# Moving the stick-breaking value-cache page loads of the decode batch from the SP DMA queue to the ACT queue, inside the attention plan

A Trainium2 kernel in raw Bass, reviewed for correctness before it was run.

## The reference

~~~python
import jax
import jax.numpy as jnp
from jax import lax
import numpy as np
D_MODEL = 1024
BATCH = 1
SEQ = 512
DEPTH = 2
DEC_BATCH = 8
DEC_SEQ = 1
PAST_LEN = 1024
PAGE_SIZE = 128
HEAD_DIM = 64
ROT_DIM = HEAD_DIM // 4
ROPE_THETA = 500000.0
NSA_HEADS = 8
NSA_GROUPS = 2
NSA_HPG = NSA_HEADS // NSA_GROUPS
CMP_STRIDE = 16
CMP_BLOCK = 2 * CMP_STRIDE
SEL_BLOCK = 64
TOP_N = 16
WINDOW = 512
SB_HEADS = 4
FOX_HEADS = 4
FORGET_BIAS_INIT = 3.0
Q_BLOCK = 128
NSA_W = NSA_HEADS * HEAD_DIM
NSA_KV_W = NSA_GROUPS * HEAD_DIM
SB_W = SB_HEADS * HEAD_DIM
FOX_W = FOX_HEADS * HEAD_DIM
N_IN = NSA_W + 6 * NSA_KV_W + 3 * NSA_HEADS + 3 * SB_W + 3 * FOX_W + FOX_HEADS + 3 * D_MODEL
D_FF = ((8 * D_MODEL + 3 * 256 - 1) // (3 * 256)) * 256
SEL_FORCE_SCORE = 1.0e4
NEG_INF = -1.0e30
RMS_EPS = 1e-6
kernel_name = 'nsa_stickbreak_fox_hybrid_step'
def rmsnorm(x, g):
    xf = x.astype(jnp.float32)
    y = xf * lax.rsqrt(jnp.mean(xf * xf, axis=-1, keepdims=True) + RMS_EPS)
    return (y * g.astype(jnp.float32)).astype(x.dtype)
def rope(x, pos):
    half = ROT_DIM // 2
    inv = ROPE_THETA ** (-jnp.arange(half, dtype=jnp.float32) / half)
    ang = pos.astype(jnp.float32)[:, None] * inv[None, :]
    cos = jnp.cos(ang)[:, None, :]
    sin = jnp.sin(ang)[:, None, :]
    xr = x[..., :ROT_DIM].astype(jnp.float32)
    x1, x2 = xr[..., :half], xr[..., half:]
    rot = jnp.concatenate([x1 * cos - x2 * sin, x2 * cos + x1 * sin], axis=-1)
    return jnp.concatenate([rot.astype(x.dtype), x[..., ROT_DIM:]], axis=-1)
def masked_softmax(s, mask):
    s = jnp.where(mask, s.astype(jnp.float32), NEG_INF)
    e = jnp.where(mask, jnp.exp(s - jnp.max(s, axis=-1, keepdims=True)), 0.0)
    return e / jnp.maximum(jnp.sum(e, axis=-1, keepdims=True), 1e-30)
def pad_rows(a, length):
    return jnp.pad(a, [(0, 0), (0, length - a.shape[1])] + [(0, 0)] * (a.ndim - 2))
def compress(k, pos_emb, w):
    B, L, G, dh = k.shape
    ch = k.reshape(B, L // CMP_STRIDE, CMP_STRIDE, G, dh)
    blocks = jnp.concatenate([ch[:, :-1], ch[:, 1:]], axis=2) + pos_emb[None, None, :, None, :]
    return jnp.einsum('bnlgd,lde->bnge', blocks, w.reshape(CMP_BLOCK, HEAD_DIM, HEAD_DIM))
def sel_blocks(kv):
    B, L = kv.shape[:2]
    return kv.reshape(B, L // SEL_BLOCK, SEL_BLOCK, 2, NSA_GROUPS, HEAD_DIM).transpose(0, 4, 1, 2, 3, 5)
def project(h, pos, w_in, b_forget):
    B, T, _ = h.shape
    p = jnp.einsum('btd,dn->btn', h, w_in)
    sizes = (NSA_W, 2 * NSA_KV_W, 2 * NSA_KV_W, 2 * NSA_KV_W, 3 * NSA_HEADS,
             3 * SB_W, 3 * FOX_W, FOX_HEADS, 3 * D_MODEL)
    parts, start = [], 0
    for s in sizes:
        parts.append(p[..., start:start + s])
        start += s
    pq, pcmp, psel, pwin, pgate, psb, pfox, pf, pmerge = parts
    q_a = rope(pq.reshape(B, T, NSA_HEADS, HEAD_DIM), pos)
    def kv_rot(a):
        a = a.reshape(B, T, 2, NSA_GROUPS, HEAD_DIM)
        return jnp.stack([rope(a[:, :, 0], pos), a[:, :, 1]], axis=2)
    kv_cmp, kv_sel, kv_win = kv_rot(pcmp), kv_rot(psel), kv_rot(pwin)
    g_a = jax.nn.sigmoid(pgate.astype(jnp.float32)).reshape(B, T, NSA_HEADS, 3)
    qkv_b = psb.reshape(B, T, 3, SB_HEADS, HEAD_DIM)
    qkv_c = pfox.reshape(B, T, 3, FOX_HEADS, HEAD_DIM)
    logf = jax.nn.log_sigmoid(pf.astype(jnp.float32) + b_forget.astype(jnp.float32))
    g_m = jax.nn.sigmoid(pmerge.astype(jnp.float32)).reshape(B, T, 3, D_MODEL)
    return q_a, kv_cmp, kv_sel, kv_win, g_a, qkv_b, qkv_c, logf, g_m
def nsa_attend(q, pos_q, gates, ck, cv, kvb, k_win, v_win, pos_win):
    B, T = q.shape[:2]
    scale = HEAD_DIM ** -0.5
    qg = q.reshape(B, T, NSA_GROUPS, NSA_HPG, HEAD_DIM)
    n_cmp = ck.shape[1]
    c_end = jnp.arange(n_cmp, dtype=jnp.int32) * CMP_STRIDE + (CMP_BLOCK - 1)
    c_mask = c_end[None, :] <= pos_q[:, None]
    p_c = masked_softmax(jnp.einsum('btghd,bngd->bghtn', qg, ck).astype(jnp.float32) * scale, c_mask)
    o_c = jnp.einsum('bghtn,bngd->btghd', p_c, cv.astype(jnp.float32))
    p_grp = jnp.sum(p_c, axis=2)
    chunk = (jnp.pad(p_grp, ((0, 0), (0, 0), (0, 0), (1, 0)))
             + jnp.pad(p_grp, ((0, 0), (0, 0), (0, 0), (0, 1))))
    n_sel = kvb.shape[2]
    imp = chunk.reshape(B, NSA_GROUPS, T, n_sel, SEL_BLOCK // CMP_STRIDE).sum(-1)
    blk = jnp.arange(n_sel, dtype=jnp.int32)[None, :]
    cur = (pos_q // SEL_BLOCK)[:, None]
    valid = blk * SEL_BLOCK <= pos_q[:, None]
    forced = (blk == 0) | (blk == cur) | (blk == cur - 1)
    score = jnp.where(valid, jnp.where(forced, SEL_FORCE_SCORE, imp), -1.0)
    n_top = min(TOP_N, n_sel)
    _, idx = lax.top_k(score, n_top)
    bi = jnp.arange(B)[:, None, None, None]
    gi = jnp.arange(NSA_GROUPS)[None, :, None, None]
    kv_g = kvb[bi, gi, idx]
    n_key = n_top * SEL_BLOCK
    k_s = kv_g[..., 0, :].reshape(B, NSA_GROUPS, T, n_key, HEAD_DIM)
    v_s = kv_g[..., 1, :].reshape(B, NSA_GROUPS, T, n_key, HEAD_DIM)
    kpos = (idx[..., None] * SEL_BLOCK + jnp.arange(SEL_BLOCK, dtype=jnp.int32)).reshape(B, NSA_GROUPS, T, n_key)
    s_mask = (kpos <= pos_q[None, None, :, None])[:, :, None]
    p_s = masked_softmax(jnp.einsum('btghd,bgtkd->bghtk', qg, k_s).astype(jnp.float32) * scale, s_mask)
    o_s = jnp.einsum('bghtk,bgtkd->btghd', p_s, v_s.astype(jnp.float32))
    w_mask = ((pos_win[None, :] <= pos_q[:, None]) & (pos_q[:, None] - pos_win[None, :] <= WINDOW)
              & (pos_win[None, :] >= 0))
    p_w = masked_softmax(jnp.einsum('btghd,bsgd->bghts', qg, k_win).astype(jnp.float32) * scale, w_mask)
    o_w = jnp.einsum('bghts,bsgd->btghd', p_w, v_win.astype(jnp.float32))
    g = gates.reshape(B, T, NSA_GROUPS, NSA_HPG, 3)
    o = g[..., 0:1] * o_c + g[..., 1:2] * o_s + g[..., 2:3] * o_w
    return o.reshape(B, T, NSA_W).astype(q.dtype)
def stick_breaking(q, k, v, pos_q, pos_k):
    B, T = q.shape[:2]
    z = jnp.einsum('bthd,bshd->bhts', q, k).astype(jnp.float32) * (HEAD_DIM ** -0.5)
    mask = pos_k[None, :] < pos_q[:, None]
    log_keep = jnp.where(mask, jax.nn.log_sigmoid(-z), 0.0)
    after = lax.cumsum(log_keep, axis=3, reverse=True) - log_keep
    w = jnp.where(mask, jnp.exp(jax.nn.log_sigmoid(z) + after), 0.0)
    o = jnp.einsum('bhts,bshd->bthd', w, v.astype(jnp.float32))
    return o.reshape(B, T, SB_W).astype(q.dtype)
def forgetting_attn(q, k, v, cum_q, cum_k, pos_q, pos_k):
    B, T = q.shape[:2]
    s = (jnp.einsum('bthd,bshd->bhts', q, k).astype(jnp.float32) * (HEAD_DIM ** -0.5)
         + jnp.swapaxes(cum_q, 1, 2)[:, :, :, None] - jnp.swapaxes(cum_k, 1, 2)[:, :, None, :])
    mask = pos_k[None, :] <= pos_q[:, None]
    p = masked_softmax(s, mask)
    o = jnp.einsum('bhts,bshd->bthd', p, v.astype(jnp.float32))
    return o.reshape(B, T, FOX_W).astype(q.dtype)
def merge_branches(o_a, o_b, o_c, g_m, w_up_nsa, w_up_sb, w_up_fox, w_out):
    u = (g_m[:, :, 0] * jnp.einsum('btc,cd->btd', o_a, w_up_nsa)
         + g_m[:, :, 1] * jnp.einsum('btc,cd->btd', o_b, w_up_sb)
         + g_m[:, :, 2] * jnp.einsum('btc,cd->btd', o_c, w_up_fox))
    return jnp.einsum('btd,de->bte', u.astype(w_out.dtype), w_out)
def swiglu(h, w_gate, w_up, w_down):
    return jnp.einsum('btf,fd->btd', jax.nn.silu(jnp.einsum('btd,df->btf', h, w_gate))
                      * jnp.einsum('btd,df->btf', h, w_up), w_down)
def prompt_mixers(h, w_in, b_forget, cmp_pos, w_cmp_k, w_cmp_v):
    B, S, _ = h.shape
    pos = jnp.arange(S, dtype=jnp.int32)
    q_a, kv_cmp, kv_sel, kv_win, g_a, qkv_b, qkv_c, logf, g_m = project(h, pos, w_in, b_forget)
    l_pad = -(-S // SEL_BLOCK) * SEL_BLOCK
    kv_cmp_p = pad_rows(kv_cmp, l_pad)
    ck = compress(kv_cmp_p[:, :, 0], cmp_pos, w_cmp_k)
    cv = compress(kv_cmp_p[:, :, 1], cmp_pos, w_cmp_v)
    kvb = sel_blocks(pad_rows(kv_sel, l_pad))
    win_pad = jnp.pad(kv_win, ((0, 0), (WINDOW, 0), (0, 0), (0, 0), (0, 0)))
    q_b, k_b, v_b = qkv_b[:, :, 0], qkv_b[:, :, 1], qkv_b[:, :, 2]
    q_c, k_c, v_c = qkv_c[:, :, 0], qkv_c[:, :, 1], qkv_c[:, :, 2]
    cum = lax.cumsum(logf, axis=1)
    def block(i):
        q0 = i * Q_BLOCK
        pos_q = q0 + jnp.arange(Q_BLOCK, dtype=jnp.int32)
        rows = lambda a: lax.dynamic_slice_in_dim(a, q0, Q_BLOCK, axis=1)
        wkv = lax.dynamic_slice_in_dim(win_pad, q0, WINDOW + Q_BLOCK, axis=1)
        pos_w = q0 - WINDOW + jnp.arange(WINDOW + Q_BLOCK, dtype=jnp.int32)
        o_a = nsa_attend(rows(q_a), pos_q, rows(g_a), ck, cv, kvb, wkv[:, :, 0], wkv[:, :, 1], pos_w)
        o_b = stick_breaking(rows(q_b), k_b, v_b, pos_q, pos)
        o_c = forgetting_attn(rows(q_c), k_c, v_c, rows(cum), cum, pos_q, pos)
        return o_a, o_b, o_c
    o_a, o_b, o_c = lax.map(block, jnp.arange(S // Q_BLOCK, dtype=jnp.int32))
    unblock = lambda o: jnp.swapaxes(o, 0, 1).reshape(B, S, o.shape[-1])
    win_keep = min(WINDOW, S)
    states = (kv_cmp, kv_sel, qkv_b[:, :, 1:], qkv_c[:, :, 1:], logf, kv_win[:, S - win_keep:])
    return unblock(o_a), unblock(o_b), unblock(o_c), g_m, states
def sample_mixers(h, c_cmp, c_sel, c_sb, c_fox, c_logf, s_win, page_table,
                  w_in, b_forget, cmp_pos, w_cmp_k, w_cmp_v):
    Bd, T, _ = h.shape
    pos = PAST_LEN + jnp.arange(T, dtype=jnp.int32)
    q_a, kv_cmp, kv_sel, kv_win, g_a, qkv_b, qkv_c, logf, g_m = project(h, pos, w_in, b_forget)
    def past(pool):
        g = pool[page_table]
        return g.reshape((Bd, g.shape[1] * g.shape[2]) + pool.shape[2:])
    L = PAST_LEN + T
    l_pad = -(-L // SEL_BLOCK) * SEL_BLOCK
    all_cmp = pad_rows(jnp.concatenate([past(c_cmp), kv_cmp], axis=1), l_pad)
    ck = compress(all_cmp[:, :, 0], cmp_pos, w_cmp_k)
    cv = compress(all_cmp[:, :, 1], cmp_pos, w_cmp_v)
    kvb = sel_blocks(pad_rows(jnp.concatenate([past(c_sel), kv_sel], axis=1), l_pad))
    wb = s_win.shape[1]
    win_all = jnp.concatenate([s_win, kv_win], axis=1)
    pos_w = PAST_LEN - wb + jnp.arange(wb + T, dtype=jnp.int32)
    o_a = nsa_attend(q_a, pos, g_a, ck, cv, kvb, win_all[:, :, 0], win_all[:, :, 1], pos_w)
    pos_k = jnp.arange(L, dtype=jnp.int32)
    sb_all = jnp.concatenate([past(c_sb), qkv_b[:, :, 1:]], axis=1)
    o_b = stick_breaking(qkv_b[:, :, 0], sb_all[:, :, 0], sb_all[:, :, 1], pos, pos_k)
    fox_all = jnp.concatenate([past(c_fox), qkv_c[:, :, 1:]], axis=1)
    cum = lax.cumsum(jnp.concatenate([past(c_logf).astype(jnp.float32), logf], axis=1), axis=1)
    o_c = forgetting_attn(qkv_c[:, :, 0], fox_all[:, :, 0], fox_all[:, :, 1], cum[:, PAST_LEN:], cum, pos, pos_k)
    states = (kv_cmp, kv_sel, qkv_b[:, :, 1:], qkv_c[:, :, 1:], logf, win_all[:, T:])
    return o_a, o_b, o_c, g_m, states
def setup_inputs(seed: int = 0) -> dict:
    key = jax.random.key(seed)
    ks = jax.random.split(key, 32)
    n_pages = PAST_LEN // PAGE_SIZE
    n_pool = (DEC_BATCH * n_pages * 5) // 4
    win_buf = min(WINDOW, PAST_LEN)
    nrm = lambda k, shape, s: jax.random.normal(k, shape, jnp.float32) * s
    page_table = jax.random.permutation(ks[8], n_pool)[:DEC_BATCH * n_pages].reshape(DEC_BATCH, n_pages).astype(jnp.int32)
    return {
        'x_prompt': nrm(ks[0], (BATCH, SEQ, D_MODEL), 1.0),
        'x_sample': nrm(ks[1], (DEC_BATCH, DEC_SEQ, D_MODEL), 1.0),
        'cache_nsa_cmp_kv': nrm(ks[2], (DEPTH, n_pool, PAGE_SIZE, 2, NSA_GROUPS, HEAD_DIM), 1.0),
        'cache_nsa_sel_kv': nrm(ks[3], (DEPTH, n_pool, PAGE_SIZE, 2, NSA_GROUPS, HEAD_DIM), 1.0),
        'cache_sb_kv': nrm(ks[4], (DEPTH, n_pool, PAGE_SIZE, 2, SB_HEADS, HEAD_DIM), 1.0),
        'cache_fox_kv': nrm(ks[5], (DEPTH, n_pool, PAGE_SIZE, 2, FOX_HEADS, HEAD_DIM), 1.0),
        'cache_fox_logf': jax.nn.log_sigmoid(FORGET_BIAS_INIT + nrm(ks[6], (DEPTH, n_pool, PAGE_SIZE, FOX_HEADS), 1.0)),
        'state_nsa_win_kv': nrm(ks[7], (DEPTH, DEC_BATCH, win_buf, 2, NSA_GROUPS, HEAD_DIM), 1.0),
        'page_table': page_table,
        'norm_mix_g': 1.0 + nrm(ks[9], (DEPTH, D_MODEL), 0.02),
        'norm_ffn_g': 1.0 + nrm(ks[10], (DEPTH, D_MODEL), 0.02),
        'norm_final_g': 1.0 + nrm(ks[11], (D_MODEL,), 0.02),
        'w_in': nrm(ks[12], (DEPTH, D_MODEL, N_IN), D_MODEL ** -0.5),
        'b_forget': FORGET_BIAS_INIT + nrm(ks[13], (DEPTH, FOX_HEADS), 0.1),
        'cmp_pos': nrm(ks[14], (DEPTH, CMP_BLOCK, HEAD_DIM), 0.1),
        'w_cmp_k': nrm(ks[15], (DEPTH, CMP_BLOCK * HEAD_DIM, HEAD_DIM), (CMP_BLOCK * HEAD_DIM) ** -0.5),
        'w_cmp_v': nrm(ks[16], (DEPTH, CMP_BLOCK * HEAD_DIM, HEAD_DIM), (CMP_BLOCK * HEAD_DIM) ** -0.5),
        'w_up_nsa': nrm(ks[17], (DEPTH, NSA_W, D_MODEL), NSA_W ** -0.5),
        'w_up_sb': nrm(ks[18], (DEPTH, SB_W, D_MODEL), SB_W ** -0.5),
        'w_up_fox': nrm(ks[19], (DEPTH, FOX_W, D_MODEL), FOX_W ** -0.5),
        'w_out': nrm(ks[20], (DEPTH, D_MODEL, D_MODEL), D_MODEL ** -0.5),
        'w_ffn_gate': nrm(ks[21], (DEPTH, D_MODEL, D_FF), D_MODEL ** -0.5),
        'w_ffn_up': nrm(ks[22], (DEPTH, D_MODEL, D_FF), D_MODEL ** -0.5),
        'w_ffn_down': nrm(ks[23], (DEPTH, D_FF, D_MODEL), D_FF ** -0.5),
    }
def reference(x_prompt, x_sample, cache_nsa_cmp_kv, cache_nsa_sel_kv, cache_sb_kv, cache_fox_kv,
              cache_fox_logf, state_nsa_win_kv, page_table, norm_mix_g, norm_ffn_g, norm_final_g,
              w_in, b_forget, cmp_pos, w_cmp_k, w_cmp_v, w_up_nsa, w_up_sb, w_up_fox, w_out,
              w_ffn_gate, w_ffn_up, w_ffn_down):
    xp, xs = x_prompt, x_sample
    p_states, s_states = [], []
    for l in range(DEPTH):
        hp = rmsnorm(xp, norm_mix_g[l])
        a_p, b_p, c_p, gm_p, st_p = prompt_mixers(hp, w_in[l], b_forget[l], cmp_pos[l], w_cmp_k[l], w_cmp_v[l])
        xp = xp + merge_branches(a_p, b_p, c_p, gm_p, w_up_nsa[l], w_up_sb[l], w_up_fox[l], w_out[l])
        hs = rmsnorm(xs, norm_mix_g[l])
        a_s, b_s, c_s, gm_s, st_s = sample_mixers(
            hs, cache_nsa_cmp_kv[l], cache_nsa_sel_kv[l], cache_sb_kv[l], cache_fox_kv[l],
            cache_fox_logf[l], state_nsa_win_kv[l], page_table,
            w_in[l], b_forget[l], cmp_pos[l], w_cmp_k[l], w_cmp_v[l])
        xs = xs + merge_branches(a_s, b_s, c_s, gm_s, w_up_nsa[l], w_up_sb[l], w_up_fox[l], w_out[l])
        xp = xp + swiglu(rmsnorm(xp, norm_ffn_g[l]), w_ffn_gate[l], w_ffn_up[l], w_ffn_down[l])
        xs = xs + swiglu(rmsnorm(xs, norm_ffn_g[l]), w_ffn_gate[l], w_ffn_up[l], w_ffn_down[l])
        p_states.append(st_p)
        s_states.append(st_s)
    y_prompt = rmsnorm(xp, norm_final_g)
    y_sample = rmsnorm(xs, norm_final_g)
    stk = lambda sts, i: jnp.stack([st[i] for st in sts], axis=0)
    return (y_prompt, y_sample,
            stk(p_states, 0), stk(p_states, 1), stk(p_states, 2), stk(p_states, 3), stk(p_states, 4), stk(p_states, 5),
            stk(s_states, 0), stk(s_states, 1), stk(s_states, 2), stk(s_states, 3), stk(s_states, 4), stk(s_states, 5))
_drawn_inputs = setup_inputs
def setup_inputs(seed=0):
    import zlib
    import numpy as np
    out = dict(_drawn_inputs(seed))
    spreads = {}
    factors = {'norm_ffn_g': 2.902, 'norm_final_g': 2.828}
    for name, (base, spread) in spreads.items():
        noise = np.random.default_rng([zlib.crc32(name.encode()), seed]).standard_normal(out[name].shape)
        drawn = base * np.exp(spread * noise) if base else spread * noise
        out[name] = jnp.asarray(drawn.astype(out[name].dtype))
    for name, factor in factors.items():
        out[name] = (out[name] * factor).astype(out[name].dtype)
    return out
~~~

## The kernel before

This version passed the check below.

Parts that the change does not touch are left out, as marked.

~~~python
import concourse.bass as bass
from concourse import mybir
from contextlib import ExitStack
import numpy as np
P = 128
D = 1024
KD = D // P
SEQ, NS = 512, 8
T = SEQ + NS
H2 = T // 2
TT = SEQ // P
DEPTH = 2
PAST, PAGE = 1024, 128
NPG = PAST // PAGE
NPOOL = NS * NPG * 5 // 4
DH = 64
G = 2
STRIDE, CBLK = 16, 32
NCP = SEQ // STRIDE - 1
NCS = PAST // STRIDE - 1
NBLK = PAST // 64
WIN = 512
DFF = 2816
NF = DFF // P
N_IN = 5916
NEG = -1.0e30
EPS = 1e-6
SCALE = DH ** -0.5
CMPK, CMPV, SELK, SELV, WINK, WINV, SBQ, SBK, SBV, FXQ, FXK, FXV = 4, 5, 6, 7, 8, 9, 10, 12, 14, 16, 18, 20
NT = 22
QTILES = (0, 1, 2, 3, SBQ, SBQ + 1, FXQ, FXQ + 1)
ROPE = (0, 1, 2, 3, CMPK, SELK, WINK)
NAT = (CMPK, CMPV, SELK, SELV, WINK, WINV, SBK, SBK + 1, SBV, SBV + 1, FXK, FXK + 1, FXV, FXV + 1)
EARLY, LATE = NAT.index(SBK) + 1, NAT.index(FXK + 1) + 1
STORED = (("cmp", 0, 2), ("sel", 2, 2), ("win", 4, 2), ("sb", 6, 4), ("fox", 10, 4))
NATV = (SELV, WINV, SBV, SBV + 1, FXV, FXV + 1)
NATK = tuple(t for t in NAT if t not in NATV)
# ... lines 38 to 44 left out
NCONST = _c
NKEEP = CONST["mcausal"][0]
CHUNKS = ([("in", c) for c in range(6)] + [("cmp", 0)]
# ... lines 48 to 50 left out
RING = 3
NCH = len(CHUNKS)
assert NCH % RING == 0
UNITS = ([("cmp", b, h) for b in range(NS) for h in range(2)] + [("selk", b + 4 * i, 0) for b in range(4) for i in range(2)]
# ... lines 55 to 57 left out
NU = len(UNITS)
USLOTS, OWN_SLOTS = 8, 6
NKU = UNITS.index(("selv", 0, 0))
KSTEPS = {"cmp": 2, "selk": 2, "wink": 1, "fxk": 2, "sbk": 2}
UT = (4, 5, 6, 7, 12, 13, 14, 15)
NMG, NOUT = 6, 2
NG = 2 * (NMG + NOUT) + NF
ACT_CHAIN, DVE_CHAIN = 12, 84
PAIRS = [("nsa", t) for t in range(4)] + [("fox", 0), ("fox", 1)]
SOFT = [(p, br) for p in range(4) for br in ("cmp", "sel", "win")] + [(4, "fox"), (5, "fox")]
ITEMS = [(u, i) for u in range(len(SOFT)) for i in range(TT)]
# ... lines 69 to 71 left out
MOVED_A, MOVED_D = ([sum(not joint(m) or m % 2 == d for m in range(n)) for n in range(len(ITEMS) + 1)] for d in range(2))
STEPS = ([(("selk", b, 0), ("selk", b + 4, 0), j) for b in range(4) for j in range(2)]
         + [(("wink", b, 0), ("wink", b + 4, 0), 0) for b in range(4)]
         + [(("fxk", b, h), ("sbk", b, h), j) for b in range(NS) for h in range(2) for j in range(2)])
SEL_END, WIN_END, NSTEP = 7, 11, len(STEPS)
TURNS = []
# ... lines 78 to 84 left out
TURN_OF = {t: n for n, t in enumerate(TURNS)}
BEHIND = CHUNKS.index(("mg", 0, 0))
CMPT = 4 * NS
HALVES = ([(2 * n + c, h, name, k) for n in range(4)
# ... lines 89 to 104 left out
SQUARES = (Squares(0), Squares(1))
# ... lines 106 to 149 left out
PLAN = in_order()
UPS = [p[1:] for p in PLAN if p[0] == "up"]
UP_BANK = [2 if n >= 7 and n % 2 else 7 for n in range(len(UPS))]
STEP_OF = {t: (i, s) for i, (a, b, j) in enumerate(STEPS) for s, t in enumerate(((a, j), (b, j)))}
BANK_OF = [5 if u[0] == "sbk" else 4 for u, j in TURNS]
FREED_BY = [max([m for m in range(n) if BANK_OF[m] == BANK_OF[n]], default=-1) for n in range(len(TURNS))]
# ... lines 156 to 183 left out
def build(nc, A, out):
    f32, bf16, i32 = mybir.dt.float32, mybir.dt.bfloat16, mybir.dt.int32
    ALU, ACT, AX = mybir.AluOpType, mybir.ActivationFunctionType, mybir.AxisListType
    PER = layer_counts()
    ctx = ExitStack()
    with ctx:
        def sb(name, shape, dt=f32):
            return ctx.enter_context(nc.sbuf_tensor(name, shape, dt))
        xT = sb("xT", [P, KD, T])
        hT = sb("hT", [P, KD, T])
        PT = sb("PT", [P, NT, T])
        ring = sb("ring", [P, RING, 4096])
        ARENA = 6500
# ... lines 197 to 221 left out
        LF = sb("LF", [P, NPG, NS, 4])
# ... lines 223 to 235 left out
        ps = ctx.enter_context(nc.psum_tensor("ps", [P, 8, 512], f32))
# ... lines 237 to 249 left out
        KC = arena[:, 0:4 * 8 * 162].rearrange("p (v g m n) -> p v g m n", v=2, g=G, m=8)
        W_OWN, W_POS = 2 * PAST // STRIDE, (2 * PAST + SEQ) // STRIDE
        cvT = ar(5184, 2, NCS)
        WC = [ring[:, 0, 1024 * j:1024 * (j + 1)].rearrange("p (m e) -> p m e", m=STRIDE) for j in range(2)]
# ... lines 254 to 257 left out
        Z = [ps[:, b:b + 3, :].rearrange("p b c -> p (b c)") for b in (0, 4)]
        ZSET = (0, 0, 0, 1)
# ... lines 260 to 263 left out
        ZS = arena[64:96, 0:1024]
        LFP = ar(4880, 512)[0:NS * NPG]
        KT = [ar(5396, 2, 512), ar(2320, 2, 512)]
        dg = ar(4372, 3, 64)[0:64]
        DM, pcT, t17 = ar(4564, 160)[0:NS], ar(4724, 64)[0:64], ar(4788, 4, 20)[0:64]
        UP = ar(0, 12, T)
        FT = ar(0, 7, H2)
        WS = [units[:, :, :].rearrange("p a b -> p (a b)")[:, 2048 * i:2048 * (i + 1)].rearrange("p (s k n) -> p s k n", s=4, k=KD // 2)
              for i in range(2)]
        allunits, allvnat = (units[:, :, :].rearrange("p a b -> p (a b)"), vnat[:, :, :, :].rearrange("p a b c -> p (a b c)"))
        MG = allvnat[:, 0:8 * H2].rearrange("p (q f t) -> p q f t", q=2, f=2)
        NK = NF // 2
# ... lines 276 to 280 left out
        DS = [space[:, 1408 * i:1408 * (i + 1)].rearrange("p (k n) -> p k n", k=NK) for space in (U0, H0) for i in range(2)]
# ... lines 282 to 291 left out
        BT = three(arena[:, 2080:2080 + 12 * H2], quarter(1))
        MT, OT_ = three(allunits, quarter(1)), three(hT[:, :, :].rearrange("p a b -> p (a b)"), merged(1))
        MS = [[(allunits[:, 3120 + 512 * i:3632 + 512 * i] if i < 5 else allvnat[:, 8 * H2:8 * H2 + 512]).rearrange("p (k n) -> p k n", k=4)
               for i in range(3 * q, 3 * q + 3)] for q in range(2)]
        def C(name, rows=P):
            a, n = CONST[name]
            return cst[0:rows, a:a + n]
# ... lines 299 to 305 left out
        for name in list(PER) + ["x_in", "const_in", "const_ok", "xt_ps", "xt_in", "y_ps", "y_ev", "y_dma", "win_dma", "pg_in",
                                 "post_ps", "dve_chain", "act_chain", "init_z"] \
                + [f"w{i}" for i in range(RING)] + [f"u{i}" for i in range(USLOTS)]:
            sems[name] = ctx.enter_context(nc.semaphore(name))
        VALUE_SEM = {"selv": "v_sel", "winv": "v_sel", "fxv": "v_fox", "sbv": "v_sb"}
        CREDIT = {name: PER[name] for name in ("p_6", "p_4", "v_sel", "v_fox", "v_sb", "r_2", "r_d")}
        BASE = {"x_upd": KD}
        regs = {}
        def in_layers(eng, l):
            if "layer" not in regs.setdefault(eng.engine, {}):
                regs[eng.engine].update(layer=eng.alloc_register("layer"), value=eng.alloc_register("wait_value"))
            eng.reg_mov(regs[eng.engine]["layer"], l)
            return Layer(0)
# ... lines 319 to 360 left out
        def weights_in(eng, l, ch):
            n = CHUNKS.index(ch)
            eng.wait_ge(sems[f"w{n % RING}"], count(eng, l, w_per[n % RING], w_at[n]))
            return ring[:, n % RING, :]
        def unit_slot(n):
            i = n % USLOTS
            return units[:, i, :] if i < OWN_SLOTS else ring[:, BEHIND % RING, 2048 + 1024 * (i - OWN_SLOTS):3072 + 1024 * (i - OWN_SLOTS)]
        def unit_in(eng, l, u):
            n = UNITS.index(u)
            eng.wait_ge(sems[f"u{n % USLOTS}"], count(eng, l, u_per[n % USLOTS], u_at[n]))
            return unit_slot(n)
        def turned_weights(n, hh):
# ... lines 373 to 385 left out
        def _(sp):
# ... lines 387 to 390 left out
            dma(cst[:, P:NKEEP], A["consts"][:, P:NKEEP]).then_inc(sems["const_in"], 16)
            dma(pgt[:, :], A["page_table"].rearrange("(a b) n -> a (b n)", a=1)).then_inc(sems["pg_in"], 16)
            def load_chunk(l, n):
                ch = CHUNKS[n]
# ... lines 395 to 402 left out
                def put(at, k, cols, src):
                    dma(slot[:, at:at + k * cols].rearrange("p (k n) -> p k n", k=k), src).then_inc(sem, 16)
                if ch == ("in", 0):
                    put(0, KD, 512, w_in[:, :, 0:512])
                elif ch == ("in", 2):
                    v = slot.rearrange("p (k n) -> p k n", k=KD)
                    dma(v[:, :, 0:280], w_in[:, :, 1024:1304]).then_inc(sem, 16)
                    dma(v[:, :, 280:284], w_in[:, :, 2840:2844]).then_inc(sem, 16)
                elif ch[0] == "in":
                    c0 = (0, 512, 1024, 1304, 1816, 2328)[ch[1]]
# ... lines 413 to 419 left out
                elif ch[0] == "up":
                    cs = slice(ch[1] * 512, ch[1] * 512 + 512)
                    for g in range(G):
                        dst = slot[g * DH:(g + 1) * DH, 0:2048].rearrange("d (t n) -> d t n", t=4)
                        src = A["w_up_nsa"][l].rearrange("(g t d) n -> g d t n", g=G, t=4)[g][:, :, cs]
                        dma(dst, src).then_inc(sem, 16)
                    dst = slot[:, 2048:3072].rearrange("p (k n) -> p k n", k=2)
                    dma(dst, A["w_up_sb"][l].rearrange("(k p) n -> p k n", p=P)[:, :, cs]).then_inc(sem, 16)
                    dst = slot[:, 3072:4096].rearrange("p (k n) -> p k n", k=2)
                    dma(dst, A["w_up_fox"][l].rearrange("(k p) n -> p k n", p=P)[:, :, cs]).then_inc(sem, 16)
                elif ch[0] == "out":
                    put(0, KD, 512, A["w_out"][l].rearrange("(k p) n -> p k n", p=P)[:, :, ch[1] * 512:ch[1] * 512 + 512])
# ... lines 432 to 434 left out
                else:
                    put(0, NF // 2, 256, A["w_ffn_down"][l].rearrange("(h k p) n -> h p k n", h=2, p=P)[ch[2]][:, :, ch[1] * 256:ch[1] * 256 + 256])
            page_regs = [sp.alloc_register(f"pages{i}") for i in range(NS * NPG // 2)]
            page_reg = sp.alloc_register("page")
            held = set()
            def load_unit(l, n):
                kind, b, h = UNITS[n]
                m = n - USLOTS
                src = unit_read[m] if m >= 0 else unit_read[last_in[n % USLOTS]]
                slot, sem = unit_slot(n), sems[f"u{n % USLOTS}"]
                def page(i):
                    (sp.reg_div if i % 2 else sp.reg_mod)(page_reg, page_regs[i // 2], NPOOL)
                    return sp.snap(page_reg, min_val=0, max_val=NPOOL - 1)
                def pages_known(first, n):
                    for k in range(first // 2, (first + n) // 2):
                        if k not in held:
                            held.add(k)
                            sp.reg_load(page_regs[k], pgt[0:1, 2 * k:2 * k + 1])
                            sp.reg_load(page_reg, pgt[0:1, 2 * k + 1:2 * k + 2])
                            sp.reg_mul(page_reg, page_reg, NPOOL)
                            sp.reg_add(page_regs[k], page_regs[k], page_reg)
                def rows(name):
                    a = A[name]
                    spec = "l n r t h d -> (l n) r (t h d)" if len(a.shape) == 6 else "l n r h -> (l n) (r h)"
                    return a.rearrange(spec)
                def free():
                    if OWN_SLOTS <= n < USLOTS:
                        sp.wait_ge(sems["proj_ps"], at(sp, "proj_ps", Layer(0), NT))
                    sp.wait_ge(sems[src[0]], at(sp, src[0], Layer(0 if m >= 0 else -1), src[1]))
                if kind == "fxk" and h == 1:
                    first = page(b * NPG)
                    if b == 0:
                        sp.wait_ge(sems["cvs_ps"], at(sp, "cvs_ps", Layer(0), 2))
                    for i in range(b * NPG, (b + 1) * NPG):
                        pg = page(i) if i > b * NPG else first
                        dma(LFP[i:i + 1, :], rows("cache_fox_logf")[bass.ds(l * NPOOL + pg, 1)]).then_inc(sems["lf_in"], 16)
                if kind in ("wink", "winv"):
                    c0 = 0 if kind == "wink" else P
                    free()
                    w = A["state_nsa_win_kv"].rearrange("l b (j p) t h d -> (l b) p j (t h d)", p=P)
                    dma(slot[:, 0:512].rearrange("p (j c) -> p j c", j=4), w[l * NS + b][:, :, c0:c0 + P]).then_inc(sem, 16)
                else:
                    name, c0, cols = {"cmp": ("cache_nsa_cmp_kv", 0, 256), "selk": ("cache_nsa_sel_kv", 0, 128),
                                      "selv": ("cache_nsa_sel_kv", 128, 128), "fxk": ("cache_fox_kv", 0, 256),
                                      "fxv": ("cache_fox_kv", 256, 256), "sbk": ("cache_sb_kv", 0, 256),
                                      "sbv": ("cache_sb_kv", 256, 256)}[kind]
                    k = 1024 // cols
                    pages_known(b * NPG + h * k, k)
                    first = page(b * NPG + h * k)
                    free()
                    for j in range(k):
                        pg = page(b * NPG + h * k + j) if j else first
                        if kind == "cmp":
                            dma(slot[j % 2 * DH:(j % 2 + 1) * DH, j // 2 * 512:(j // 2 + 1) * 512],
                                rows(name)[l * NPOOL + pg].rearrange("(r a) c -> r (a c)", a=2)).then_inc(sem, 16)
                            continue
                        dma(slot[:, j * cols:(j + 1) * cols], rows(name)[l * NPOOL + pg][:, c0:c0 + cols]).then_inc(sem, 16)
            with sp.Fori(0, DEPTH) as l:
                in_layers(sp, l)
                for n in range(RING + 3):
                    load_chunk(l, n)
                    if n == RING:
                        dma(out["s_win"].rearrange("l b r t h d -> (l b) r (t h d)")[bass.ds(l * NS, NS), 0:WIN - 1],
                            A["state_nsa_win_kv"].rearrange("l b r t h d -> (l b) r (t h d)")[bass.ds(l * NS, NS), 1:WIN]).then_inc(sems["win_dma"], 16)
                sp.wait_ge(sems["pg_in"], 16)
                for n in range(OWN_SLOTS):
                    load_unit(l, n)
                for n in range(RING + 3, BEHIND):
                    load_chunk(l, n)
                for n in range(OWN_SLOTS, NU):
                    load_unit(l, n)
                for n in range(BEHIND, NCH):
                    load_chunk(l, n)
            sp.wait_ge(sems["win_dma"], 16 * DEPTH)
        @block.tensor
        def _(pe):
            mm = nc.tensor.matmul
            def tp(o, i, n):
                return nc.tensor.transpose(o, i, ident[0:n, 0:n])
            for name in ("p_6", "p_4", "v_sel", "v_fox", "v_sb"):
                pe.sem_inc(sems[name], PER[name])
            pe.wait_ge(sems["x_in"], 16 * 3)
            for k in range(KD):
                if k >= 2:
                    pe.wait_ge(sems["x_upd"], k - 1)
                    if k % 2:
                        pe.wait_ge(sems["r_d"], k // 2)
                for t in range(TT):
                    tp(ps[:, 2 * (k % 2), t * P:(t + 1) * P], xnat[:, t, k * P:(k + 1) * P], P)
                tp(ps[:, 2 * (k % 2) + 1, 0:NS], xnat[0:NS, TT, k * P:(k + 1) * P], NS).then_inc(sems["xt_ps"], 1)
            pe.wait_ge(sems["const_in"], 16 * 9)
            for i in range(DEPTH):
                tp(ps[:, 4, i * STRIDE:(i + 1) * STRIDE], posn[:, i, :], STRIDE)
            tp(ps[:, 4, DEPTH * STRIDE:DEPTH * STRIDE + (2 * DEPTH + 1) * KD], scales, (2 * DEPTH + 1) * KD).then_inc(sems["post_ps"], 1)
            OT = [[0, 1, 2, 3], [SBQ, SBQ + 1], [FXQ, FXQ + 1]]
            def total(l, w, h):
# ... lines 531 to 534 left out
                mm(ps[:, bank, 0:H2], C("ones")[:, 0:P], sq[:, sums.place[sums.last[h]]], start=False, stop=True).then_inc(sems["sum_ps"], 1)
            def tile(b, pairs, before=lambda k: None):
                n = len(pairs)
                for k, (w, a) in enumerate(pairs):
# ... lines 539 to 547 left out
            def project(l):
                def post(i):
                    pe.wait_ge(sems["proj_ev"], at(pe, "proj_ev", l, i + 1))
                    if i in ROPE:
                        r = ROPE.index(i)
                        if r >= 1:
                            pe.wait_ge(sems["rope_done"], at(pe, "rope_done", l, r))
# ... lines 555 to 558 left out
                def nat(i):
                    if i not in NAT:
                        return
                    n = NAT.index(i)
                    if i in ROPE:
                        pe.wait_ge(sems["rope_done"], at(pe, "rope_done", l, ROPE.index(i) + 1))
                    if n >= 2:
                        pe.wait_ge(sems["nat_ev"], at(pe, "nat_ev", l, n - 1))
# ... lines 567 to 569 left out
                for i in range(NT):
# ... lines 571 to 590 left out
                    if i == WINV:
                        pe.wait_ge(sems["rope_done"], at(pe, "rope_done", l, ROPE.index(WINK)))
                        for t in range(TT):
                            for k in range(KD):
# ... lines 595 to 724 left out
            ZO = (0, 512, 1024, 896)
# ... lines 726 to 763 left out
            def up(l, br, c, h):
# ... lines 765 to 775 left out
                last.then_inc(sems["up_ps"], 1)
            def sc(l, part):
                if part == 0:
                    for b in range(NS):
# ... lines 780 to 842 left out
            def news(l, c):
# ... lines 844 to 863 left out
                last.then_inc(sems["snew"], 1)
            def zs(l, part):
                if part == 1:
                    pe.wait_ge(sems["s_ev"], at(pe, "s_ev", l, 4))
# ... lines 868 to 871 left out
                elif part == 2:
# ... lines 873 to 876 left out
                    last.then_inc(sems["zc_ps"], 1)
            def value_s(l, b, h):
                sk = dict(stop=True, skip_group_check=True)
                if (b, h) == (0, 0):
# ... lines 881 to 903 left out
                fox.then_inc(sems["v_fox"], 1)
                stick.then_inc(sems["v_sb"], 1)
                sel.then_inc(sems["v_sel"], 1)
            def attend(l):
# ... lines 908 to 915 left out
            def so(l):
# ... lines 917 to 926 left out
                last.then_inc(sems["so_ps"], 1)
            def seven(l, g, w1, w2, ws, base, x, t, free, between=lambda part: None):
                def product(bank, w, a, first=False):
                    for k in range(KD // 2):
# ... lines 931 to 967 left out
            def merge(l):
# ... lines 969 to 1005 left out
                for hf in range(2):
# ... lines 1007 to 1018 left out
                    seven(l, 2 * (NMG + hf), w1, w2, [[MS[q][0], MS[q][1], w1[q][:, :, P:2 * P], MS[q][2]] for q in range(2)], 4, merged, OT_, free,
                          lambda part: total(l, 1, 0) if hf and part == "last" else None)
            def ffn(l):
                lo, hi = slice(0, P), slice(P, 2 * P)
                for j in range(NF // 2):
# ... lines 1024 to 1036 left out
                    seven(l, 2 * (NMG + NOUT + j), w1, w2, ws, 8, quarter, BT, free,
                          lambda part: total(l, 1, 1) if j == 0 and part == "first" else None)
                a, b, d, e, f = 6, 7, 2, 3, 4
                def long(bank, w, x, first=True, amid=lambda k: None):
                    for k in range(NK):
                        amid(k)
                        last = mm(ps[:, bank, 0:H2], w[:, k, :], x[k] if x is D2 else x[:, k, :], start=first and k == 0, stop=True, skip_group_check=True)
                    return last
                for n in range(4):
# ... lines 1046 to 1048 left out
                    w1, w2 = (weights_in(pe, l, ("down", n, h))[:, 0:NK * 256].rearrange("p (k n) -> p k n", k=NK) if not h else
                              ring[:, CHUNKS.index(("down", n, h)) % RING, 0:NK * 256].rearrange("p (k n) -> p k n", k=NK) for h in range(2))
                    got("r_7", n)
                    if n == 0:
# ... lines 1053 to 1074 left out
                    if n:
                        pe.wait_ge(sems["x_upd"], at(pe, "x_upd", l, KD + 2 * n))
                    long(f, w2[:, :, hi], D4, True, lambda k: total(l.next, 0, 1) if n == 3 and k == 5 else None).then_inc(sems["p_4"], 1)
            total(0, 0, 1)
            with pe.Fori(0, DEPTH) as i:
# ... lines 1080 to 1082 left out
                attend(l)
                merge(l)
                ffn(l)
            total(DEPTH, 0, 0)
            for k in range(KD):
                pe.wait_ge(sems["h_ready"], at(pe, "h_ready", DEPTH, KD + k + 1))
                if k >= 2:
                    pe.wait_ge(sems["y_ev"], k - 1)
                for t in range(TT):
                    tp(ps[:, 2 + 2 * (k % 2), t * P:(t + 1) * P], hT[:, k, t * P:(t + 1) * P], P)
                tp(ps[0:NS, 3 + 2 * (k % 2), 0:P], hT[:, k, SEQ:T], P).then_inc(sems["y_ps"], 1)
        @block.scalar
        def _(act):
            fn = nc.scalar.activation
            dma = act.dma_start
            for j, g in enumerate([A[n][i] for i in range(DEPTH) for n in ("norm_mix_g", "norm_ffn_g")] + [A["norm_final_g"]]):
                dma(scales[j * KD:(j + 1) * KD], g.rearrange("(k p) -> k p", p=P)).then_inc(sems["const_in"], 16)
            dma(posn[:, :, :], A["cmp_pos"].rearrange("l (m a) d -> m l (a d)", a=2)).then_inc(sems["const_in"], 16)
            dma(hT[:, :, :].rearrange("p a b -> p (a b)")[:, 0:NCONST - NKEEP], A["consts"][:, NKEEP:NCONST]).then_inc(sems["const_in"], 16)
            dma(bfb[:, :, :], A["b_forget"].rearrange("l h -> (l h)").partition_broadcast(P)).then_inc(sems["const_in"], 16)
            act.wait_ge(sems["const_ok"], 1)
            def norm(l, w):
                sums = SQUARES[w]
                fn(root[:, :], epsb[:, :], ACT.Sqrt)
                def square(e):
                    t, h, name, n = HALVES[w][e]
                    act.wait_ge(sems[name], at(act, name, l, n) if w else count(act, l, PER[name], n))
                    if e in sums.before:
                        act.wait_ge(sems["sq_used"], at(act, "sq_used", l, 12 * w + sums.nth[sums.before[e]]))
                    fn(sq[:, sums.place[e]] if e in sums.place else sqsum[:, h], xT[:, t, h * H2:(h + 1) * H2], ACT.Square).then_inc(sems["sq_ready"], 1)
                def take_root(n, h):
                    act.wait_ge(sems["sum_ps"], at(act, "sum_ps", l, 2 * w + n))
                    fn(rs[:, h], ps[:, 6 * w + h, 0:H2], ACT.Sqrt, bias=epsb[:, 0:1], scale=1.0 / D).then_inc(sems["rs_ready"], 1)
                for e in range(15):
                    square(e)
                take_root(1, 0 if w else 1)
                square(15)
                take_root(2, 1 if w else 0)
            def project(l):
                rows = lambda a: a.rearrange("p (t c) -> p t c", t=TT)
                names = {CMPK: ("cmp", 0), CMPV: ("cmp", P), SELK: ("sel", 0), SELV: ("sel", P), WINK: ("win", 0), WINV: ("win", P),
                         SBK: ("sb", 0), SBK + 1: ("sb", P), SBV: ("sb", 256), SBV + 1: ("sb", 256 + P),
                         FXK: ("fox", 0), FXK + 1: ("fox", P), FXV: ("fox", 256), FXV + 1: ("fox", 256 + P)}
                def store(n):
                    t = NAT[n]
                    act.wait_ge(sems["nat_ev"], at(act, "nat_ev", l, n + 1))
                    src = vnat[:, NATV.index(t), :, :] if t in NATV else rows(knat[:, NATK.index(t), :])
                    name, c0 = names[t]
                    dst = out["p_" + name].rearrange("l a (t p) k h d -> (l a) p t (k h d)", p=P)[dl[0]][:, :, c0:c0 + P]
                    act.dma_start(dst, src).then_inc(sems["early_dma" if n < EARLY else "key_dma" if n < LATE else "out_dma"], 16)
                def store_new(name, n, w):
                    if name == "win":
                        dst = out["s_win"].rearrange("l b r k h d -> l b r (k h d)")[dl[0]][:, WIN - 1, :]
                    else:
                        dst = out["s_" + name].rearrange("l b s k h d -> l (b s) (k h d)")[dl[0]]
                    act.dma_start(dst, natS[0:NS, n:n + w, :].rearrange("p a b -> p (a b)")).then_inc(sems["out_dma"], 16)
                def gates():
# ... lines 1140 to 1162 left out
            def compress(l, store_new):
# ... lines 1164 to 1176 left out
                    for name, n, w in STORED:
                        store_new(name, n, w)
                def store_gates():
                    act.wait_ge(sems["lf_done"], at(act, "lf_done", l, 1))
                    with nc.allow_non_contiguous_dma(reason="gates and log-forget values: a few kilobytes"):
                        act.dma_start(out["p_logf"].rearrange("l a (t p) h -> (l a) p t h", p=P)[dl[0]], lfn[:, :, :]).then_inc(sems["out_dma"], 16)
                        act.dma_start(out["s_logf"].rearrange("l b s h -> l (b s) h")[dl[0]], lfs[:, :]).then_inc(sems["out_dma"], 16)
                        act.wait_ge(sems["gate_sig"], at(act, "gate_sig", l, 1))
                        act.dma_start(g64[:, :], gsmp[:, 0:24]).then_inc(sems["sig_dma"], 16)
                        act.dma_start(l32[:, :], lfs[:, :]).then_inc(sems["sig_dma"], 16)
                for q in range(4):
                    for kv in range(2):
                        turned(q, kv)
                        if (q, kv) == (0, 1):
                            store_rows()
                        elif (q, kv) == (1, 0):
                            store_gates()
                act.wait_ge(sems["sig_dma"], at(act, "sig_dma", l, 32))
                act.wait_ge(sems["out_dma"], at(act, "out_dma", l, PER["out_dma"]))
                act.sem_inc(sems["new_ready"], 1)
            acts, layer, dl = [0], [0], [0]
            def link(ins):
                acts[0] += 1
                ins.then_inc(sems["act_chain"], 1)
                act.wait_ge(sems["act_chain"], count(act, layer[0], ACT_CHAIN, acts[0]))
            def exponentials(l, n):
                u, i = ITEMS[n]
                w = NCP if SOFT[u][1] == "cmp" else (i + 1) * P
                act.wait_ge(sems["nm_ready"], at(act, "nm_ready", l, n + 1))
                if n >= 2:
                    act.wait_ge(sems["pt_ps"], at(act, "pt_ps", l, 2 * (n - 1)))
                for hh in range(2):
                    fn(Pb[:, n % 2, hh, 0:w], ps[:, hh, 0:w], ACT.Exp, bias=nm[:, n % 2, hh:hh + 1], accum_out=sm[:, n % 2, hh:hh + 1]
                       ).then_inc(sems["exp_done"], 1)
            def turn(l, n, hh):
                if hh != joint(n) or joint(n) and n % 2:
                    return
                u, i = ITEMS[n]
                act.wait_ge(sems["pt_ps"], at(act, "pt_ps", l, 2 * n + hh + 1))
                if i <= 1 and u >= 1:
                    act.wait_ge(sems["pv_done"], at(act, "pv_done", l, 2 * u))
                to, source = turned_weights(n, 0)
                fn(to, source, ACT.Copy).then_inc(sems["pt_ev_a"], 1)
# ... lines 1220 to 1237 left out
            def stick_v(l, hd):
                if hd % 2:
                    act.wait_ge(sems["sb_pv"], at(act, "sb_pv", l, hd + 1))
                    fn(PT[:, SBQ + hd // 2, 0:SEQ], ps[:, 3, :], ACT.Copy).then_inc(sems["o_ev"], 1)
            def sc(l, part):
                if part == 0:
                    act.wait_ge(sems["sc_nm"], at(act, "sc_nm", l, 1))
                    fn(pc[:, 0:NCS], ps[0:64, 5, 64:64 + NCS], ACT.Exp, bias=s1[:, 0:1], accum_out=s1[:, 1:2]).then_inc(sems["sc_exp"], 1)
            def soft(l, i):
                S, rows = ((SS, 64), (SW, 64), (SF, 32))[i]
                act.wait_ge(sems["s_nm"], at(act, "s_nm", l, i + 1))
                fn(S[0:rows], S[0:rows], ACT.Exp, bias=s1[0:rows, 4 + 4 * i:5 + 4 * i], accum_out=s1[0:rows, 5 + 4 * i:6 + 4 * i]).then_inc(sems["s_exp"], 1)
            def zs(l, part):
                if part == 1:
                    act.wait_ge(sems["zt_ps"], at(act, "zt_ps", l, 1))
                    link(fn(za, ps[:, 7, 0:256], ACT.Abs))
                    link(fn(za, za, ACT.Exp, scale=-1.0))
                    fn(za, za, ACT.Ln, bias=1.0).then_inc(sems["z_abs"], 1)
                elif part == 3:
                    act.wait_ge(sems["z_sum"], at(act, "z_sum", l, 1))
                    fn(zw[:, :, :].rearrange("p j c -> p (j c)"), za, ACT.Exp).then_inc(sems["z_w"], 1)
            def attend(l):
                for part in PLAN:
                    {"exp": exponentials, "turn": turn, "values": values, "stick": stick, "behind": behind, "stick_v": stick_v,
                     "sc": sc, "soft": soft, "zs": zs}.get(part[0], lambda *_: None)(l, *part[1:])
            def merge(l):
                for hf in range(2):
                    for m in range(12 if hf else 4):
                        act.wait_ge(sems["mt_ps"], at(act, "mt_ps", l, 4 * hf + m + 1))
                        if hf and m == 0:
                            act.wait_ge(sems["u_ready"], at(act, "u_ready", l, 4))
                        fn(half(UP[:, m if hf else 4 + m, :]), pair(2 * ((m + 3 * hf) % 4)), ACT.Copy).then_inc(sems["mt_ev"], 1)
                    for br in range(3):
                        i = 3 * hf + br
                        def copies(name, made, f, t):
                            for q in range(2):
                                act.wait_ge(sems[name], at(act, name, l, 2 * i + q + 1))
                                if i and name == "f_1":
                                    act.wait_ge(sems["mul"], at(act, "mul", l, 4 * (i - 1) + 3 + q))
                                fn(MG[:, q, f, t * H2:(t + 1) * H2], ps[:, 3 * q, 0:H2], ACT.Copy).then_inc(sems[made], 1)
                        def sigmoid(name, f, t):
                            for q in range(2):
                                to = MG[:, q, f, t * H2:(t + 1) * H2]
                                act.wait_ge(sems[name], at(act, name, l, 2 * i + q + 1))
                                fn(to, ps[:, 3 * q, 0:H2] if name == "f_21" else to, ACT.Sigmoid).then_inc(sems["sig"], 1)
                        copies("f_1", "c_1", 0, 0)
# ... lines 1284 to 1309 left out
            with act.Fori(0, DEPTH) as i:
                dl[0] = i
                l = layer[0] = in_layers(act, i)
                compress(l, project(l))
# ... lines 1314 to 1326 left out
        def _(pool):
            with pool.Fori(0, DEPTH) as i0:
                l = in_layers(pool, i0)
                pool.wait_ge(sems["rope_done"], at(pool, "rope_done", l, ROPE.index(CMPK) + 1))
                pool.wait_ge(sems["proj_ev"], at(pool, "proj_ev", l, CMPV + 1))
                for kv in range(2):
# ... lines 1333 to 1346 left out
                for n, (u, i) in enumerate(ITEMS):
# ... lines 1348 to 1350 left out
                    for hh in range(2):
# ... lines 1352 to 1356 left out
                        else:
                            c = (idx + 4 * hh) * 3 + ("cmp", "sel", "win").index(br)
                            last = nc.gpsimd.tensor_scalar(p, p, one, gnat[:, i, c:c + 1], ALU.mult, ALU.mult)
                        last.then_inc(sems["p_scaled"], 1)
# ... lines 1361 to 1420 left out
        def _(dve):
# ... lines 1422 to 1444 left out
            for k in range(KD):
# ... lines 1446 to 1448 left out
                if k:
                    accumulate(0, 0, 2 * k - 2)
                    accumulate(0, 0, 2 * k - 1)
            def norm(l, w, g, early=lambda: None, amid=lambda: None):
                for n, t in enumerate((0, 1) if w else (1, 0)):
                    dve.wait_ge(sems["rs_ready"], at(dve, "rs_ready", l, 2 * w + n + 1))
# ... lines 1455 to 1587 left out
            nb = NBLK
            def sc(l, part):
                if part == 0:
                    dve.wait_ge(sems["sc_ps"], at(dve, "sc_ps", l, 1))
# ... lines 1592 to 1633 left out
            SOFTS = ((SS, 64, 1024), (SW, 64, 512), (SF, 32, 1024))
            def soft(l, i):
                S, rows, n = SOFTS[i]
                dve.wait_ge(sems["snew"], at(dve, "snew", l, i + 1))
# ... lines 1638 to 1646 left out
                c = 4 + 4 * i
                v.tensor_reduce(s1[0:rows, c:c + 1], S[0:rows], AX.X, ALU.max, negate=True).then_inc(sems["s_nm"], 1)
            def weigh_s(l, i):
                S, rows, n = SOFTS[i]
# ... lines 1651 to 1655 left out
                own(v.tensor_scalar(S[0:rows], S[0:rows], s1[0:rows, c + 2:c + 3], None, ALU.mult), "s_p", l, i + 1)
                v.tensor_scalar(dg[0:rows, i, 0:rows], ident[0:rows, 0:rows], S[0:rows, n:n + 1], None, ALU.mult).then_inc(sems["dg"], 1)
            def zs(l, part):
                if part == 0:
                    v.tensor_copy(ZS, ps[32:64, 6:8, :].rearrange("p a c -> p (a c)")).then_inc(sems["s_ev"], 1)
# ... lines 1661 to 1663 left out
                elif part == 3:
                    dve.wait_ge(sems["zc_ps"], at(dve, "zc_ps", l, 1))
                    link(v.tensor_copy(za, ps[:, 5, 0:256]))
                    v.tensor_tensor(za, za, ps[:, 7, 0:256], ALU.add).then_inc(sems["z_sum"], 1)
            def value_s(l, b, h):
                if not h:
                    return
# ... lines 1671 to 1775 left out
            def ffn(l):
# ... lines 1777 to 1779 left out
                for j in range(NF // 2):
                    a, b, d = ([ps[:, 3 * q + i, 0:H2] for q in range(2)] for i in range(3))
                    c11, c12, c22 = ((FT[:, i], FT[:, i2]) for i, i2 in ((0, 4), (1, 5), (3, 6)))
                    def mult(m, other, name):
                        i = (0, 3, 2, 1).index(m)
                        dve.wait_ge(sems["silu"], at(dve, "silu", l, 4 * j + i + 1))
                        dve.wait_ge(sems[name], at(dve, name, l, {"d_11": 2 * NMG, "d_12": 2 * NMG}.get(name, 2 * (NMG + NOUT)) + 2 * j + 2))
                        v.tensor_tensor(PT[:, 2 * j + m // 2, m % 2 * H2:(m % 2 + 1) * H2], FT[:, m], other, ALU.mult).then_inc(sems["hid"], 1)
                    for q in range(2):
# ... lines 1789 to 1872 left out
def constants():
# ... lines 1874 to 1905 left out
    put("blk", np.tile(np.arange(1, NBLK - 1), (64, 1)).astype(np.float32))
# ... lines 1907 to 1914 left out
_INS = ["x_prompt", "x_sample", "cache_nsa_cmp_kv", "cache_nsa_sel_kv", "cache_sb_kv", "cache_fox_kv", "cache_fox_logf",
        "state_nsa_win_kv", "page_table", "norm_mix_g", "norm_ffn_g", "norm_final_g", "w_in", "b_forget", "cmp_pos",
        "w_cmp_k", "w_cmp_v", "w_up_nsa", "w_up_sb", "w_up_fox", "w_out", "w_ffn_gate", "w_ffn_up", "w_ffn_down"]
_OUTS = [("y_prompt", (1, SEQ, D)), ("y_sample", (NS, 1, D)),
# ... lines 1919 to 1922 left out
def kernel(**inputs):
# ... lines 1924 to 1931 left out
    args = {n[3:]: nc.dram_tensor(n, a.shape, mybir.dt.from_np(a.dtype), kind="ExternalInput").ap() for n, a in arrays.items()}
    outs = {n: nc.dram_tensor(f"out_{n}", s, mybir.dt.float32, kind="ExternalOutput").ap() for n, s in _OUTS}
# ... lines 1934 to 1937 left out
~~~

## The change

The decode value pages were all issued by SP, whose unit loads queue behind one another. The change leaves the first sample's `sbv` units on SP. ACT issues the other fourteen at its own points in `PLAN`: it reads the page numbers from `pgt`, waits for the previous value step on `v_sb`, and starts the four page copies. The slots, the per-slot semaphores and the increment counts stay as they were, so the PE side needs no change.

~~~diff
--- before.py
+++ after.py
@@ -501,9 +501,10 @@
                     load_unit(l, n)
                 for n in range(RING + 3, BEHIND):
                     load_chunk(l, n)
                 for n in range(OWN_SLOTS, NU):
-                    load_unit(l, n)
+                    if UNITS[n][0] != "sbv" or UNITS[n][1] == 0:
+                        load_unit(l, n)
                 for n in range(BEHIND, NCH):
                     load_chunk(l, n)
             sp.wait_ge(sems["win_dma"], 16 * DEPTH)
         @block.tensor
@@ -1100,8 +1101,9 @@
             dma(posn[:, :, :], A["cmp_pos"].rearrange("l (m a) d -> m l (a d)", a=2)).then_inc(sems["const_in"], 16)
             dma(hT[:, :, :].rearrange("p a b -> p (a b)")[:, 0:NCONST - NKEEP], A["consts"][:, NKEEP:NCONST]).then_inc(sems["const_in"], 16)
             dma(bfb[:, :, :], A["b_forget"].rearrange("l h -> (l h)").partition_broadcast(P)).then_inc(sems["const_in"], 16)
             act.wait_ge(sems["const_ok"], 1)
+            act.wait_ge(sems["pg_in"], 16)
             def norm(l, w):
                 sums = SQUARES[w]
                 fn(root[:, :], epsb[:, :], ACT.Sqrt)
                 def square(e):
@@ -1194,8 +1196,23 @@
                 act.wait_ge(sems["sig_dma"], at(act, "sig_dma", l, 32))
                 act.wait_ge(sems["out_dma"], at(act, "out_dma", l, PER["out_dma"]))
                 act.sem_inc(sems["new_ready"], 1)
             acts, layer, dl = [0], [0], [0]
+            pages = [act.alloc_register(f"act_page{i}") for i in range(4)]
+            def value_s(l, b, h):
+                last = 2 * b + h - 1
+                if last < 0 or last // 2 == NS - 1:
+                    return
+                b, h = last // 2, last % 2
+                n = UNITS.index(("sbv", b + 1, h))
+                slot, sem = unit_slot(n), sems[f"u{n % USLOTS}"]
+                for i in range(4):
+                    act.reg_load(pages[i], pgt[0:1, (b + 1) * NPG + 4 * h + i:(b + 1) * NPG + 4 * h + i + 1])
+                act.wait_ge(sems["v_sb"], at(act, "v_sb", l, 2 * b + h + 1))
+                rows = A["cache_sb_kv"].rearrange("l n r t h d -> (l n) r (t h d)")
+                for i in range(4):
+                    pg = act.snap(pages[i], min_val=0, max_val=NPOOL - 1)
+                    act.dma_start(slot[:, i * 256:(i + 1) * 256], rows[dl[0] * NPOOL + pg][:, 256:512]).then_inc(sem, 16)
             def link(ins):
                 acts[0] += 1
                 ins.then_inc(sems["act_chain"], 1)
                 act.wait_ge(sems["act_chain"], count(act, layer[0], ACT_CHAIN, acts[0]))
@@ -1258,9 +1275,9 @@
                     fn(zw[:, :, :].rearrange("p j c -> p (j c)"), za, ACT.Exp).then_inc(sems["z_w"], 1)
             def attend(l):
                 for part in PLAN:
                     {"exp": exponentials, "turn": turn, "values": values, "stick": stick, "behind": behind, "stick_v": stick_v,
-                     "sc": sc, "soft": soft, "zs": zs}.get(part[0], lambda *_: None)(l, *part[1:])
+                     "sc": sc, "soft": soft, "zs": zs, "value_s": value_s}.get(part[0], lambda *_: None)(l, *part[1:])
             def merge(l):
                 for hf in range(2):
                     for m in range(12 if hf else 4):
                         act.wait_ge(sems["mt_ps"], at(act, "mt_ps", l, 4 * hf + m + 1))
~~~

## The check

The check is the build for the chip, then a run in the instruction-level simulator with its race detector on. The run must end, and the outputs must be finite and agree with the reference within bounds. The ways it can end:

A. it passes
B. a data race: two accesses to the same memory (SBUF, PSUM or DRAM) that nothing orders, a PSUM bank conflict among them
C. a semaphore race: a wait that different increments can meet, or an increment or clear that is not ordered with a wait and can change what the wait sees
D. deadlock or hang: instructions wait on each other for ever, whether the build finds the cycle, the simulator stops, or the run times out
E. NaN or inf turns up in an output or on the way
F. wrong values: finite, but they differ from the reference by more than the check allows
G. a read of memory that was never written or still holds another tile's data, or an access out of bounds
H. the build refuses the kernel: no space, an operand or instruction that the hardware rules do not allow, or a check of the builder such as low-precision accumulation
I. the chip stops the program with an error

## The review, before the run

**Coverage.** `last = 2 * b + h - 1` runs from -1 to 14. ACT skips -1 and 14 and handles 0 to 13, which gives `sbv` (1,0) to (7,1), fourteen units. SP keeps (0,0) and (0,1). Every unit is loaded exactly once per layer.

**Counts.** Each unit is four DMAs of 16, as in `load_unit` with `k = 1024 // 256`. The `u` totals that `unit_in` expects are therefore unchanged.

**Addresses.** The page index `(b + 1) * NPG + 4 * h + i` equals SP's `b * NPG + h * k + j`. Columns 256:512 and destination `i * 256` also match. `dl[0]` is set before `attend`, and the page number excludes the layer offset, which is added once. Safe.

**Page table and registers.** ACT waits `pg_in` 16 before its loop, and SP issues that load at its start. The four registers are rewritten only after the DMAs that use them have been issued in order. SP already uses the same `reg_load` and `snap` pattern. Safe.

**SP side.** Page registers are first filled by the `cmp` units, so skipping `sbv` loses none. A later SP load into an `sbv` slot still waits on that unit's own `unit_read`.

**Deadlock.** ACT at plan step s-1 waits for PE step s-2 and supplies step s. The new edges point forward in `PLAN`, provided the hidden parts follow plan order. The `v_sb` credit goes through `at`, as for SP. No cycle found.

**Slot reuse.** This is the place of least trust. SP's rule in `load_unit` is `m = n - USLOTS`, then a wait on `unit_read[m]`, with `USLOTS` = 8. The new code drops that lookup and waits `at(act, "v_sb", l, 2 * b + h + 1)`, the release of `sbv` (b,h).

That is the right release only if `sbv` (b+1,h) sits 8 units after `sbv` (b,h). One sample has one `selv` (8 pages of 128 columns), one `winv`, two `fxv` and two `sbv`, six units in all. The distance is 6 in any order that repeats per sample. The previous tenant of the slot is therefore a different unit.

The order of the value units is not shown, but `NKU = UNITS.index(("selv", 0, 0))` suggests each sample starts with `selv`. Two natural orders:

- `selv, fxv0, sbv0, winv, fxv1, sbv1`. `sbv` (b+1,0) is at 6b+8, and eight back is 6b, `selv` (b). `sbv` (b+1,1) is at 6b+11, and eight back is 6b+3, `winv` (b). Both are released by `v_sel`, per `VALUE_SEM`.
- `selv, winv, fxv0, sbv0, fxv1, sbv1`. `sbv` (b+1,0) lands on `winv` (b), again a `v_sel` unit. If `winv` is read in step (b,1), the wait is a whole step early.

In both orders the new wait names the wrong semaphore. PE order would rescue it only if the last `sel` matmul came before the `stick` matmul that carries the increment. `value_s` ends `fox.then_inc(...)`, `stick.then_inc(...)`, `sel.then_inc(...)`, which suggests `sel` is issued last. A stick completion then leaves at least one `sel` matmul whose moving or stationary read of the slot is unordered with ACT's DMA write. The simulated times may not overlap badly, but a race detector needs an ordering edge and there is none.

The change is safe under some hidden orders. One is `sbv` in the middle of a three-unit step, where the tenant belongs to step s-3. Another is an `fxv` tenant whose matmuls precede the stick ones.

**Semaphore sharing.** The `u` semaphore of a slot now has SP and ACT producers. They are ordered through PE reads if the slot release is right. If the `sel` unit's wait came after the stick matmuls, the same flaw could surface as a semaphore race.

**Numerics.** Unchanged if the data are intact. No PSUM access is added.

Chances: A 0.38, B 0.48, C 0.05, D 0.04, E 0.005, F 0.02, G 0.01, H 0.01, I 0.005.

Forecast: B

## The result

The version failed with a data race.

~~~text
RaceCondition: Single-core race (core 0)
WRITE(ring) without proper synchronization with prior op READ(ring) which is PE instruction #1982, but this WRITE is only synchronized with PE instructions through #1981. The current op is SDMA packets on HWDGE queue of Activation (qActDynamicHW) engines 0,1,2,3,4,5,6,7,8,9,10,11,12,13,14,15 (#42 on engine 0).
Prior Instruction I-10103 :  PE Matmult out=[dt.float32@ps_set+3584:[[4096, 32], [1, 128]]] in=[dt.float32@ring_set+11008:[[12288, 128], [1, 128]], dt.float32@arena_set+1412:[[6500, 128], [1, 32]]] start_tensor_calc=False stop_tensor_calc=True tile_size=(128, 32) tile_position=(0, 0) 
Current Instruction I-15579 : ACT DMACopy out=[dt.float32@ring_set+11008:[[12288, 128], [1, 256]], R64[Activation_bcreg0_lo:Activation_bcreg0_hi]] in=[dt.float32@in_cache_sb_kv_set:R[Activation_tmp_15577][[512, 128], [1, 256]], R64[Activation_bcreg0_lo:Activation_bcreg0_hi]] queue=qActDynamicHW mode=Copy oob_is_err=True cce_op=AluOpType.bypass single_packet=False ant_dge_precooked=True  update:S[u6]+=16
~~~

## The repair

A later version passed the same check. Against the failing version:

~~~diff
--- before.py
+++ after.py
@@ -1201,19 +1201,20 @@
             def value_s(l, b, h):
                 last = 2 * b + h - 1
                 if last < 0 or last // 2 == NS - 1:
                     return
                 b, h = last // 2, last % 2
                 n = UNITS.index(("sbv", b + 1, h))
                 slot, sem = unit_slot(n), sems[f"u{n % USLOTS}"]
                 for i in range(4):
                     act.reg_load(pages[i], pgt[0:1, (b + 1) * NPG + 4 * h + i:(b + 1) * NPG + 4 * h + i + 1])
-                act.wait_ge(sems["v_sb"], at(act, "v_sb", l, 2 * b + h + 1))
+                name, read = unit_read[n - USLOTS]
+                act.wait_ge(sems[name], at(act, name, l, read))
                 rows = A["cache_sb_kv"].rearrange("l n r t h d -> (l n) r (t h d)")
                 for i in range(4):
                     pg = act.snap(pages[i], min_val=0, max_val=NPOOL - 1)
                     act.dma_start(slot[:, i * 256:(i + 1) * 256], rows[dl[0] * NPOOL + pg][:, 256:512]).then_inc(sem, 16)
             def link(ins):
                 acts[0] += 1
                 ins.then_inc(sems["act_chain"], 1)
                 act.wait_ge(sems["act_chain"], count(act, layer[0], ACT_CHAIN, acts[0]))
             def exponentials(l, n):
~~~

## Why

**The fault.** The new ACT `value_s` reuses a unit slot without looking up who held it. In `load_unit` the rule is `m = n - USLOTS`, then `src = unit_read[m] if m >= 0 else ...`, and `free()` waits on `sems[src[0]]`. The ACT code computes the slot correctly with `unit_slot(n)`. It then waits on a fixed event, `act.wait_ge(sems["v_sb"], at(act, "v_sb", l, 2 * b + h + 1))`. That event is the release of `sbv` (b,h), the same half of the previous sample.

That would name the slot's last tenant only if consecutive `sbv` units of one half were `USLOTS` = 8 apart. With 1024 columns per slot, one sample has one `selv`, one `winv`, two `fxv` and two `sbv`. In an order that repeats per sample the distance is 6, so the slot last held another unit. `VALUE_SEM` gives `selv` and `winv` the semaphore `v_sel` and `fxv` the semaphore `v_fox`. Reaching a `v_sb` count does not show the end of their reads, unless PE issues those reads before the stick matmul that carries the increment.

**Reading the message.** `ring` has 3 × 4096 = 12288 columns per partition. Offset 11008 is 2 × 4096 + 2048 + 768. That is column 768 of slot 6, and the DMA's `S[u6]+=16` agrees. Column 768 is 3 × 256, so the write is the copy with `i` = 3, the fourth page of an `sbv` unit.

The prior read is a PE matmul with 128 columns of the same slot at column 768 as moving operand. It is PE instruction #1982, and ACT's waits cover PE only through #1981. So ACT's waits could be met while PE still had this read of the old tenant to make, and no edge joined that read to the write.

**Who held the slot.** Column 768 cannot be `winv` data, because that unit loads only 512 columns. It fits `selv` page 6 (6 × 128) or the first half of the fourth page of an `fxv` unit (3 × 256).

One possible order is `selv, fxv, sbv, winv, fxv, sbv`. There `sbv` (b+1,0) lies eight units after `selv` (b), which would match. The full `UNITS` list and the matmul order in PE's `value_s` are not printed, so the tenant stays open. So do the identity of #1981 and the trip. That #1981 is the stick matmul carrying the `v_sb` increment is likely, since the wait in front of this DMA is on `v_sb`. The message does not say it.

**The repair.** It replaces the one wait with `name, read = unit_read[n - USLOTS]` and `act.wait_ge(sems[name], at(act, name, l, read))`. This is the lookup SP uses. For every unit that ACT loads, `n - USLOTS` is not negative, because the `cmp` and key units come first.

The new wait is met only after the tenant's last read, so the DMA is truly ordered behind it. That cures the fault rather than hiding it. It also shows that the table entry for the failing unit differs from `("v_sb", 2 * b + h + 1)`: an equal entry would have left the same wait and the same race.

The repair changes nothing else. Moving the loads to ACT, the `pg_in` wait, the four registers, the skip in SP's loop and the `PLAN` dispatch all remain, and the version passed. None of them caused this failure.

## On a chip

The hazard is real on a chip: the Trainium skill's architecture overview says that engines run in parallel and that unsynchronised access to the same memory is a real hazard, so a page copy that lands early would give the matmul new `sbv` bytes in place of the old values. The reported read comes only one PE instruction after the covered one, so the DMA's start-up time may often hide it; nothing shown measures that, and nothing guarantees it.

## The review in hindsight

The review was right, in cause and letter. The deciding step was to set SP's rule `m = n - USLOTS` against the new wait and count six value units per sample: "The distance is 6 in any order that repeats per sample." From that it followed that a `v_sb` count could not release the slot in general.

It then used `stick.then_inc(...)` before `sel.then_inc(...)` to argue that a `sel` read could remain after the stick increment. Those lines show the order in which increments are attached, not the order of issue, and the review worded this as a suggestion. The message, with one uncovered PE read, agrees with it but does not name the unit.

One small flaw lies in "In both orders the new wait names the wrong semaphore". In the second order `sbv` (b+1,1) is at 6b+11 and eight back is 6b+3, which is `sbv` (b,0). There the wait on `v_sb` would be the right semaphore and late enough. That order's other case, `winv` as tenant, cannot be the reported one either, since column 768 lies past its 512 columns.

## What to carry to other kernels

When loads into a rotating set of slots move to another engine, carry over the lookup of the slot's previous tenant, not only the address and the completion semaphore. The previous item of the same kind is the previous tenant only if the distance between the two equals the number of slots, so count that distance. A semaphore attached to one stream of reads does not cover another stream's reads that are issued after it in the same step, even when the two are a single instruction apart.
